# A change to a kernel

A Trainium2 kernel in Tile. Each change is traced through the code before it is run; then its result is given, and at the end why.

## The inputs

From the reference program:

~~~python
D_MODEL = 1024
BATCH = 1
SEQ = 2048
DEPTH = 1
EPS = 1e-6
D_FF = 4 * D_MODEL
M_HEADS = 4
M_DV = D_MODEL // 8
M_DQK = M_DV // 2
M_CONV = 5
M_CHUNK = 128
A_HEADS = 4
A_NOPE = D_MODEL // 8
A_ROPE = D_MODEL // 16
A_DV = D_MODEL // 8
A_DH = A_NOPE + A_ROPE
Q_LORA = D_MODEL // 4
KV_LORA = D_MODEL // 8
ROPE_THETA = 10000.0
Q_BLOCK = 128
M_QK_W = M_HEADS * M_DQK
M_V_W = M_HEADS * M_DV
N_GATES = 4 * M_HEADS
D_MIX = M_HEADS * M_DV + A_HEADS * A_DV
IN_WIDTHS = (M_QK_W, M_QK_W, M_V_W, M_V_W, N_GATES, Q_LORA, KV_LORA, A_ROPE)
D_IN = M_QK_W * 2 + M_V_W * 2 + N_GATES + Q_LORA + KV_LORA + A_ROPE
kernel_name = "hybrid_mlstm_mla_encoder_layer"
_drawn_inputs = setup_inputs
def setup_inputs(seed: int = 0) -> dict:
    key = jax.random.key(seed)
    ks = jax.random.split(key, 24)
    f32 = jnp.float32
    def nrm(k, shape, scale):
        return jax.random.normal(k, shape, f32) * scale
    def gain(k, shape):
        return 1.0 + 0.02 * jax.random.normal(k, shape, f32)
    x = jax.random.normal(ks[0], (BATCH, SEQ, D_MODEL), f32)
    offset = jax.random.randint(ks[1], (BATCH, 1), 0, 1024, dtype=jnp.int32)
    positions = (jnp.arange(SEQ, dtype=jnp.int32)[None, :] + offset).astype(jnp.int32)
    gb = jax.random.normal(ks[2], (DEPTH, 4, M_HEADS), f32)
    forget_bias = 3.0 + jnp.linspace(0.0, 3.0, M_HEADS, dtype=f32)
    b_gates = jnp.stack([0.1 * gb[:, 0], forget_bias + 0.3 * gb[:, 1],
                         0.1 * gb[:, 2], forget_bias + 0.3 * gb[:, 3]], axis=1).reshape(DEPTH, N_GATES)
    return {
        "x": x,
        "positions": positions,
        "g_mix_norm": gain(ks[3], (DEPTH, D_MODEL)),
        "w_in": nrm(ks[4], (DEPTH, D_MODEL, D_IN), D_MODEL ** -0.5),
        "conv_w": nrm(ks[5], (DEPTH, M_CONV, 2 * M_QK_W), M_CONV ** -0.5),
        "conv_b": nrm(ks[6], (DEPTH, 2 * M_QK_W), 0.01),
        "b_gates": b_gates,
        "g_mlstm_out": gain(ks[7], (DEPTH, M_V_W)),
        "g_cq": gain(ks[8], (DEPTH, Q_LORA)),
        "g_ckv": gain(ks[9], (DEPTH, KV_LORA)),
        "w_uq": nrm(ks[10], (DEPTH, Q_LORA, A_HEADS * A_DH), Q_LORA ** -0.5),
        "w_ukv": nrm(ks[11], (DEPTH, KV_LORA, A_HEADS * (A_NOPE + A_DV)), KV_LORA ** -0.5),
        "g_q": gain(ks[12], (DEPTH, A_DH)),
        "g_k": gain(ks[13], (DEPTH, A_DH)),
        "w_out": nrm(ks[14], (DEPTH, D_MIX, D_MODEL), D_MIX ** -0.5),
        "g_ffn_norm": gain(ks[15], (DEPTH, D_MODEL)),
        "w_ff1": nrm(ks[16], (DEPTH, D_MODEL, D_FF), D_MODEL ** -0.5),
        "w_ff2": nrm(ks[17], (DEPTH, D_FF, D_MODEL), D_FF ** -0.5),
    }
def setup_inputs(seed=0):
    import zlib
    import numpy as np
    out = dict(_drawn_inputs(seed))
    spreads = {}
    factors = {'g_mix_norm': 4.007,
     'conv_b': 64.0,
     'g_mlstm_out': 36.046,
     'g_cq': 8.0,
     'g_ckv': 8.0,
     'g_q': 8.0,
     'g_k': 8.0,
     'g_ffn_norm': 9.071}
    for name, (base, spread) in spreads.items():
        noise = np.random.default_rng([zlib.crc32(name.encode()), seed]).standard_normal(out[name].shape)
        drawn = base * np.exp(spread * noise) if base else spread * noise
        out[name] = __import__('jax').numpy.asarray(drawn.astype(out[name].dtype))
    for name, factor in factors.items():
        out[name] = (out[name] * factor).astype(out[name].dtype)
    return out
~~~

## The kernel

This version passes the check below. Parts that the changes do not touch are left out, as marked.

~~~python
import math
from contextlib import ExitStack
import numpy as np
import concourse.bass as bass
from concourse import mybir
from concourse.masks import make_identity
F32 = mybir.dt.float32
F32R = mybir.dt.float32r
BF16 = mybir.dt.bfloat16
I32 = mybir.dt.int32
AF = mybir.ActivationFunctionType
ALU = mybir.AluOpType
AX = mybir.AxisListType
PSUM = bass.MemoryType.PSUM
DRAM = bass.MemoryType.DRAM
P = 128
MR = 1.3
S = 2048
NT = S // P
D = 1024
KD = D // P
FF = 4096
NH = 4
DQK = 64
DV = 128
NOPE = 128
ROPE = 64
DH = NOPE + ROPE
EPS = 1e-6
SCALE = DH ** -0.5
CQ, CV, CO, CR = 0, 512, 1024, 1536
NR = 464
INV2PI = 1.0 / (2.0 * math.pi)
MAGIC = 12582912.0
PI2A, PI2B, PI2C = 6.28125, 1.93500518798828125e-3, 3.019915981956752864e-7
PIMAX = 3.1415925
class Ctx:
    pass
def split(nc, hi, lo, src, g=None):
    if g is None:
        nc.scalar.copy(hi, src)
        nc.vector.tensor_tensor(lo, src, hi.bitcast(F32), op=ALU.subtract)
    else:
        nc.scalar.activation(hi, src, AF.Copy, scale=g)
        nc.vector.scalar_tensor_tensor(lo, src, g, hi.bitcast(F32), op0=ALU.mult, op1=ALU.subtract)
def rsqrt(c, out, ms, n):
    nc = c.nc
    nc.gpsimd.tensor_scalar(out, ms, EPS, None, op0=ALU.add)
    nc.gpsimd.tensor_tensor(out, out, c.mhalf[:, :n], op=ALU.pow)
def mm3(nc, out, ah, al, bh, bl, first, last):
    nc.tensor.matmul(out, ah, bh, start=first, stop=False)
    nc.tensor.matmul(out, ah, bl, start=False, stop=False)
    nc.tensor.matmul(out, al, bh, start=False, stop=last)
def consts(c, ctx):
    nc, tc = c.nc, c.tc
    pool = c.const = ctx.enter_context(tc.tile_pool(name="const", bufs=1, reuse_waits="tile"))
    c.ident = pool.tile([P, P], F32, name="ident")
    make_identity(nc, c.ident)
    c.rev = pool.tile([P, P], F32, name="rev")
    nc.gpsimd.memset(c.rev, 0.0)
    nc.gpsimd.affine_select(c.rev, c.rev, pattern=[[1, P]], compare_op=ALU.not_equal,
                            fill=1.0, base=-(P - 1), channel_multiplier=1)
    c.mhalf = pool.tile([P, 16], F32, name="mhalf")
    nc.vector.memset(c.mhalf, -0.5)
    c.vec = pool.tile([P, 48], F32, name="vec")
    c.G = pool.tile([P, 4, NH, NT], F32, name="G")
def scratch(c, ctx):
    tc = c.tc
    dr = ctx.enter_context(tc.tile_pool(name="scratch", bufs=1, space=DRAM))
    c.d_qkT = dr.tile([4, P, S], F32, name="d_qkT")
    c.d_k = dr.tile([S, 256], F32, name="d_k")
    c.d_v = dr.tile([S, 512], F32, name="d_v")
    c.d_sg = dr.tile([S, 512], F32, name="d_sg")
    c.d_qn = dr.tile([NH, P, S], F32, name="d_qn")
    c.d_kn = dr.tile([NH, P, S], F32, name="d_kn")
    c.d_qr = dr.tile([NH, ROPE, S], F32, name="d_qr")
    c.d_kr = dr.tile([NH, ROPE, S], F32, name="d_kr")
    c.d_va = dr.tile([S, 512], F32, name="d_va")
    c.d_ya = dr.tile([S, 512], F32, name="d_ya")
    c.d_yb = dr.tile([NH, P, S], F32, name="d_yb")
    c.d_gs = dr.tile([P, 2], F32, name="d_gs")
    c.d_mp = dr.tile([8, NT], F32, name="d_mp")
    c.d_M = dr.tile([P, P], F32, name="d_M")
    c.d_in = dr.tile([P, P], F32, name="d_in")
    c.d_dec = dr.tile([P, 1], F32, name="d_dec")
    c.d_C = dr.tile([NT - 1, P, 2, DV + 1], F32, name="d_C")
    c.d_rd = dr.tile([NH * NT // 2, 2, P], F32, name="d_rd")
    c.d_x1 = dr.tile([S // 2, D], F32, name="d_x1")
def bcast(ap, n):
    return ap.unsqueeze(0).to_broadcast((n, ap.shape[0]))
def phase_a(c):
    nc, tc = c.nc, c.tc
    with ExitStack() as st:
        ent = st.enter_context
        def pool(name, bufs, side="left", **kw):
            return ent(tc.tile_pool(name=name, bufs=bufs, side=side, reuse_waits="tile", **kw))
# ... lines 97 to 109 left out
        def load_x(t):
            xt = xp.tile([P, D], F32, name="xt")
            nc.sync.dma_start(xt, c.x[t * P:(t + 1) * P, :])
            return xt
        def prep(t, xt, hh, hl):
            junk = ep.tile([P, D], BF16, name="xjunk", bufs=1)
            ms = sp.tile([P, 1], F32, name="xms")
            nc.scalar.activation(junk, xt, AF.Square, scale=D ** -0.5, accum_out=ms)
            r = sp.tile([P, 1], F32, name="xr")
            rsqrt(c, r, ms, 1)
            nc.vector.tensor_scalar(xt, xt, r, None, op0=ALU.mult)
            tt = t % 4
            for g in range(2):
                pt = psT.tile([P, 4, P], F32, name="pt")
# ... lines 124 to 127 left out
        def load_w(c0, n):
            res = []
            for k in range(KD):
                raw = rp.tile([P, 512], F32, name="raw")
                nc.sync.dma_start(raw[:, :n], c.w_in[k * P:(k + 1) * P, c0:c0 + n])
                wh = wp.tile([P, 512], F32R, name="wh")
                wl = wp.tile([P, 512], F32R, name="wl")
                split(nc, wh[:, :n], wl[:, :n], raw[:, :n], gmix[:, k:k + 1])
                res.append((wh, wl))
            return res
        xts = {0: load_x(0), 1: load_x(1)}
        rows = kp.tile([64, P], F32, name="rows")
# ... lines 140 to 146 left out
        posi = kp.tile([NT, P], I32, name="posi")
        nc.scalar.dma_start(posi, c.pos.rearrange("(t p) -> t p", p=P))
        pt = psT.tile([P, 4, P], F32, name="pt")
# ... lines 150 to 155 left out
        gq = kp.tile([P, DH], F32, name="gq")
        nc.scalar.dma_start(gq, bcast(c.g_q, P))
        gk = kp.tile([P, DH], F32, name="gk")
        nc.scalar.dma_start(gk, bcast(c.g_k, P))
        gmo = gp.tile([P, 512], F32, name="gmo")
        nc.scalar.dma_start(gmo, bcast(c.g_mout, P))
        bg = gp.tile([P, 16], F32, name="bg")
        nc.scalar.dma_start(bg, bcast(c.b_gates, P))
        cb8 = gp.tile([P, 4], F32, name="cb8")
        ivf = kp.tile([P, 32], F32, name="ivf")
        nc.scalar.dma_start(ivf, bcast(c.inv_freq, P))
        cos = kp.tile([P, NT, 32], F32, name="cos")
        sin = kp.tile([P, NT, 32], F32, name="sin")
        def rope_tables():
            ang = ep.tile([P, 512], F32, name="zc")
            kk = ep.tile([P, 512], F32, name="ot")
            posr = kp.tile([NT, P], F32, name="posr")
            nc.vector.tensor_copy(posr, posi)
            pt = psT.tile([P, 4, P], F32, name="pt")
            nc.tensor.transpose(pt[:, 0, :NT], posr, c.ident[:NT, :NT])
            posf = kp.tile([P, NT], F32, name="posf")
# ... lines 177 to 180 left out
            nc.vector.tensor_scalar(kk, ang, INV2PI, MAGIC, op0=ALU.mult, op1=ALU.add)
            nc.vector.tensor_scalar(kk, kk, MAGIC, None, op0=ALU.subtract)
            for cst in (PI2A, PI2B, PI2C):
                nc.vector.scalar_tensor_tensor(ang, kk, -cst, ang, op0=ALU.mult, op1=ALU.add)
            r2 = ep.tile([P, 512], F32, name="acc", bufs=1)
# ... lines 186 to 188 left out
            for src, dst in ((ang, sin), (r2, cos)):
                nc.vector.tensor_scalar(src, src, PIMAX, -PIMAX, op0=ALU.min, op1=ALU.max)
                nc.scalar.activation(dst.rearrange("p t f -> p (t f)"), src, AF.Sin)
            nc.vector.tensor_scalar(cw[:, 0:2], cw[:, 0:2], 0.125, None, op0=ALU.mult)
            nc.vector.tensor_copy(cb8, cb)
            nc.vector.tensor_scalar(cb8[:, 0:2], cb8[:, 0:2], 0.125, None, op0=ALU.mult)
        wuqh = [kp.tile([P, 768], F32R, name=f"wuqh{k}") for k in range(2)]
        wuql = [kp.tile([P, 768], F32R, name=f"wuql{k}") for k in range(2)]
        wukh = kp.tile([P, 1024], F32R, name="wukh")
        wukl = kp.tile([P, 1024], F32R, name="wukl")
        def load_wu():
            for k in range(2):
                for j in range(2):
                    raw = rp.tile([P, 512], F32, name="raw")
                    cs = slice(j * 384, (j + 1) * 384)
                    nc.sync.dma_start(raw[:, :384], c.w_uq[k * P:(k + 1) * P, cs])
                    split(nc, wuqh[k][:, cs], wuql[k][:, cs], raw[:, :384], gcq[:, k:k + 1])
            for j in range(2):
                raw = rp.tile([P, 512], F32, name="raw")
                cs = slice(j * 512, (j + 1) * 512)
                nc.sync.dma_start(raw, c.w_ukv[:, cs])
                split(nc, wukh[:, cs], wukl[:, cs], raw, gcq[:, 2:3])
        def z_nat(hts, tl, w, n):
            hh, hl = hts[tl // 4]
            ts = slice((tl % 4) * P, (tl % 4 + 1) * P)
            pz = psZ.tile([P, 512], F32, name="pz")
            for k in range(KD):
                mm3(nc, pz[:, :n], hh[:, k, ts], hl[:, k, ts], w[k][0][:, :n], w[k][1][:, :n],
                    k == 0, k == KD - 1)
            return pz
        def rest(t, hts, w):
            pz = z_nat(hts, t % 8, w, NR)
            for half, ci in ((0, t), (2, NT - 1 - t)):
                nc.vector.tensor_tensor(
                    c.G[:, half:half + 2, :, ci],
                    pz[:, half * 4:half * 4 + 8].rearrange("p (a h) -> p a h", a=2),
                    bg[:, half * 4:half * 4 + 8].rearrange("p (a h) -> p a h", a=2), op=ALU.add)
            zr = zp.tile([P, 448], F32, name="zr")
            nc.scalar.copy(zr, pz[:, 16:NR])
            return zr
        def rope(dst, src, t, nh, tmp):
            cc = cos[:, t, :].unsqueeze(1).unsqueeze(1).to_broadcast((P, nh, 2, 32))
            ss = sin[:, t, :].unsqueeze(1).unsqueeze(1).to_broadcast((P, nh, 2, 32))
            s4 = src.rearrange("p h (a f) -> p h a f", a=2)
            d4 = dst.rearrange("p h (a f) -> p h a f", a=2)
            a, b = tmp
            nc.vector.tensor_tensor(a, s4, cc, op=ALU.mult)
            nc.vector.tensor_tensor(b, s4, ss, op=ALU.mult)
            nc.vector.tensor_tensor(d4[:, :, 0, :], a[:, :, 0, :], b[:, :, 1, :], op=ALU.subtract)
            nc.vector.tensor_tensor(d4[:, :, 1, :], a[:, :, 1, :], b[:, :, 0, :], op=ALU.add)
        mla_env = {}
        def mla_a1(t, zr):
            junk = mp.tile([P, 256], BF16, name="mjunk1")
            ms3 = sp.tile([P, 3], F32, name="ms3")
            for i, (a, b) in enumerate(((0, 256), (256, 384), (384, 448))):
                den = (256, 128, DH)[i]
                nc.scalar.activation(junk[:, :b - a], zr[:, a:b], AF.Square, scale=den ** -0.5,
                                     accum_out=ms3[:, i:i + 1])
            r2 = sp.tile([P, 2], F32, name="r2")
            rsqrt(c, r2, ms3[:, 0:2], 2)
            cn = mp.tile([P, 384], F32, name="cn")
            nc.vector.tensor_scalar(cn[:, 0:256], zr[:, 0:256], r2[:, 0:1], None, op0=ALU.mult)
            nc.vector.tensor_scalar(cn[:, 256:384], zr[:, 256:384], r2[:, 1:2], None, op0=ALU.mult)
            pt = psT.tile([P, 4, P], F32, name="pt")
            for k in range(3):
                nc.tensor.transpose(pt[:, k, :], cn[:, k * P:(k + 1) * P], c.ident)
            ch = mp.tile([P, 3, P], F32R, name="cTh", bufs=2)
            cl = mp.tile([P, 3, P], F32R, name="cTl", bufs=2)
            split(nc, ch, cl, pt[:, 0:3, :])
            mla_env[t] = [zr, ms3, ch, cl]
        def mla_a2(t):
            zr, ms3, ch, cl = mla_env[t]
            pk, pq = [], []
            for j in range(2):
                o = psM.tile([P, 512], F32, name="pm")
# ... lines 264 to 266 left out
            for j in range(2):
                o = psM.tile([P, 512], F32, name="pm")
# ... lines 269 to 273 left out
            ms8 = sp.tile([P, 8], F32, name="ms8")
            junk = mp.tile([P, 256], BF16, name="mjunk2")
            qs = [pq[h // 2][:, (h % 2) * DH:(h % 2 + 1) * DH] for h in range(NH)]
            ks = [pk[h // 2][:, (h % 2) * 256:(h % 2) * 256 + NOPE] for h in range(NH)]
            for h in range(NH):
                nc.scalar.activation(junk[:, :NOPE], ks[h], AF.Square, scale=DH ** -0.5,
                                     accum_out=ms8[:, 4 + h:5 + h])
            for h in range(NH):
                nc.scalar.activation(junk[:, :DH], qs[h], AF.Square, scale=DH ** -0.5,
                                     accum_out=ms8[:, h:h + 1])
            nc.gpsimd.tensor_scalar(ms8[:, 4:8], ms8[:, 4:8], ms3[:, 2:3], None, op0=ALU.add)
            r8 = sp.tile([P, 8], F32, name="r8")
            rsqrt(c, r8, ms8, 8)
            mla_env[t] = [zr, pk, qs, ks, r8]
        def mla_b1(t):
            tok = slice(t * P, (t + 1) * P)
            zr, pk, qs, ks, r8 = mla_env[t]
            vn = mp.tile([P, NH, DV], F32, name="vn")
# ... lines 292 to 295 left out
            kpe = mp.tile([P, 1, ROPE], F32, name="kpe")
            kpr = mp.tile([P, 1, ROPE], F32, name="kpr")
            ta = mp.tile([P, NH, 2, 32], F32, name="ta")
            tb = mp.tile([P, NH, 2, 32], F32, name="tb")
            nc.vector.tensor_tensor(kpe[:, 0, :], zr[:, 384:448], gk[:, NOPE:], op=ALU.mult)
            rope(kpr, kpe, t, 1, (ta[:, 0:1], tb[:, 0:1]))
            kn = mp.tile([P, NH, NOPE], F32, name="kn")
            kr = mp.tile([P, NH, ROPE], F32, name="kr")
            qn = mp.tile([P, NH, DH], F32, name="qn")
            qr = mp.tile([P, NH, ROPE], F32, name="qr")
# ... lines 306 to 314 left out
        def mla_b2(t):
            tok = slice(t * P, (t + 1) * P)
            kn, kr, qn, qr = mla_env.pop(t)
            kT = mp.tile([P, NH, P], F32, name="kT")
            pt = psT.tile([P, 4, P], F32, name="pt")
# ... lines 320 to 323 left out
            qT = mp.tile([P, NH, P], F32, name="qT")
            pt = psT.tile([P, 4, P], F32, name="pt")
# ... lines 326 to 329 left out
            rT = mp.tile([P, 4, P], F32, name="rT")
            pt = psT.tile([P, 4, P], F32, name="pt")
# ... lines 332 to 341 left out
        carry = gp.tile([P, 4, 4], F32, name="carry")
        def z_qk(j, ch, hts, w):
            hh, hl = hts[j % 2]
            pz = psZ.tile([P, 512], F32, name="pz")
# ... lines 346 to 349 left out
            zc = ep.tile([P, 520], F32, name="zc")
# ... lines 351 to 361 left out
            acc = ep.tile([P, 520], F32, name="acc", bufs=1)
# ... lines 363 to 366 left out
            sg = ep.tile([P, 520], F32, name="sg", bufs=1)
            nc.scalar.activation(sg[:, :n], acc[:, :n], AF.Sigmoid, bias=cb[:, ch:ch + 1],
                                 scale=8.0 if ch < 2 else 1.0)
            ot = ep.tile([P, 520], F32, name="ot")
            nc.vector.scalar_tensor_tensor(ot[:, :n], acc[:, :n], cb8[:, ch:ch + 1], sg[:, :n],
# ... lines 372 to 375 left out
            if ch >= 2:
                pt = psT.tile([P, 4, P], F32, name="pt")
                for i in range(4):
                    nc.tensor.transpose(pt[:, i, :], ot[:, i * P:(i + 1) * P], c.ident)
                kt = ep.tile([P, 4, P], F32, name="kt", bufs=1)
# ... lines 381 to 388 left out
                if last:
                    pt = psT.tile([P, 4, P], F32, name="pt")
                    nc.tensor.transpose(pt[0:2, 0, :], ot[:, 512:514], c.ident)
                    k2 = ep.tile([2, P], F32, name="k2", bufs=1)
                    nc.scalar.copy(k2, pt[0:2, 0, :])
                    nc.sync.dma_start(c.d_k[S - 2:S, cs], k2)
        def z_v(t, hts, w):
            pz = z_nat(hts, t % 8, w, 512)
            o = ep.tile([P, 512], F32, name="vo")
            nc.vector.tensor_copy(o, pz)
            nc.sync.dma_start(c.d_v[t * P:(t + 1) * P, :], o)
        def z_o(t, hts, w):
            pz = z_nat(hts, t % 8, w, 512)
            o = ep.tile([P, 512], F32, name="vo")
            nc.scalar.activation(o, pz, AF.Sigmoid)
            nc.vector.tensor_tensor(o, o, gmo, op=ALU.mult)
            nc.sync.dma_start(c.d_sg[t * P:(t + 1) * P, :], o)
        def new_ht():
            return hp.tile([P, KD, 512], F32R, name="hh"), hp.tile([P, KD, 512], F32R, name="hl")
        def prep_t(t, hts):
            if t % 4 == 0:
                hts.append(new_ht())
            xt = xts.pop(t, None)
            if xt is None:
                xt = load_x(t)
            prep(t, xt, *hts[t % 8 // 4])
# ... lines 415 to 456 left out
                        z_o(t0 + i, hts, w)
            hts = nxt
            if half == 0:
                w = wn
def gate_tables(c, ctx):
    pool = ctx.enter_context(c.tc.tile_pool(name="gate_tables", bufs=1, side="right", reuse_waits="tile"))
    c.gn = pool.tile([P, 3, P], F32, name="gn")
    c.dec = pool.tile([P, 4, NT], F32, name="decb")
def mlstm_prelude(c, psM):
    nc, tc = c.nc, c.tc
    H = P // 2
    with ExitStack() as st:
        pool = st.enter_context(tc.tile_pool(name="g_sb", bufs=1, reuse_waits="tile"))
        def bank():
            return psM.tile([P, 512], F32, name="pm")
        def sb(name, shape=(P, P)):
            return pool.tile(list(shape), F32, name=name)
        pg = bank()[:, 0:256].rearrange("p (a t) -> p a t", a=2)
        for j in range(2):
            nc.tensor.matmul(pg[0:H, j, :], c.G[:, j], c.ident, start=True, stop=True)
            nc.tensor.matmul(pg[H:P, j, :], c.G[:, 2 + j], c.rev, start=True, stop=True)
        f, li, e, w, ln, d = sb("f"), sb("li"), sb("e"), sb("w"), sb("ln"), sb("d")
        nc.vector.tensor_copy(li, pg[:, 0, :])
        nc.vector.tensor_copy(f, pg[:, 1, :])
        nc.scalar.activation(e, f, AF.Abs)
        nc.scalar.activation(e, e, AF.Exp, scale=-1.0)
        nc.vector.tensor_scalar(w, e, 1.0, None, op0=ALU.add)
        nc.scalar.activation(ln, w, AF.Ln)
        nc.vector.tensor_scalar(d, w, 1.0, None, op0=ALU.subtract)
        nc.vector.tensor_tensor(d, e, d, op=ALU.subtract)
        nc.vector.reciprocal(w, w)
        nc.vector.tensor_tensor(d, d, w, op=ALU.mult)
        nc.vector.tensor_tensor(ln, ln, d, op=ALU.add)
        nc.vector.scalar_tensor_tensor(f, f, 0.0, ln, op0=ALU.min, op1=ALU.subtract)
        b, u, cu, gs = sb("b"), sb("u"), sb("cu"), sb("gs", (P, 2))
        nc.vector.tensor_tensor_scan(b, f, f, 0.0, op0=ALU.add, op1=ALU.bypass)
        nc.vector.tensor_tensor(u, li, b, op=ALU.subtract)
        nc.vector.tensor_tensor_scan(cu, u, u, -3.0e38, op0=ALU.max, op1=ALU.bypass)
        nc.vector.tensor_copy(gs[:, 0:1], b[:, P - 1:P])
        nc.vector.tensor_copy(gs[:, 1:2], cu[:, P - 1:P])
        nc.sync.dma_start(c.d_gs, gs)
        g8 = sb("g8", (8, NT, 2))
        nc.sync.dma_start(g8, c.d_gs.rearrange("(r c) a -> r c a", c=NT))
        m8 = sb("m8", (8, NT + 1))
        nc.vector.memset(m8[:, 0:1], 0.0)
        nc.vector.tensor_tensor_scan(m8[:, 1:NT + 1], g8[:, :, 1], g8[:, :, 0], 0.0,
                                     op0=ALU.max, op1=ALU.add)
        nc.sync.dma_start(c.d_mp, m8[:, 0:NT])
        mp = sb("mp", (P, 1))
        nc.sync.dma_start(mp, c.d_mp.rearrange("r (c o) -> (r c) o", o=1))
        M, it, gd, nl, dec = sb("M"), sb("it"), sb("gd"), sb("nl", (P, 1)), sb("dec", (P, 1))
        nc.vector.tensor_scalar(M, cu, mp, None, op0=ALU.max)
        nc.vector.tensor_scalar(nl, M[:, P - 1:P], -1.0, None, op0=ALU.mult)
        nc.scalar.activation(w, u, AF.Exp, bias=nl)
        nc.scalar.activation(it, M, AF.Exp, scale=-1.0, bias=mp)
        nc.vector.tensor_tensor(gd, b, M, op=ALU.add)
        nc.scalar.activation(gd, gd, AF.Exp, scale=-1.0)
        nc.scalar.activation(dec, mp, AF.Exp, bias=nl)
        nc.sync.dma_start(c.d_dec, dec)
        for par in range(2):
            nc.sync.dma_start(
                c.dec[par * 64:(par + 1) * 64],
                c.d_dec.rearrange("(a p c) o -> p o a c", p=2, c=NT)[par].to_broadcast((64, 4, NT)))
        x1, x2 = sb("x1", (P, 3, P)), sb("x2", (P, 2, P))
        p2 = bank()[:, 0:256].rearrange("p (a t) -> p a t", a=2)
        for j, t in enumerate((M, it)):
            nc.tensor.transpose(p2[:, j, :], t, c.ident)
        nc.vector.tensor_copy(x2, p2)
        p1 = bank()[:, 0:384].rearrange("p (a t) -> p a t", a=3)
        for j, t in enumerate((u, w, gd)):
            nc.tensor.transpose(p1[:, j, :], t, c.ident)
        nc.vector.tensor_copy(x1, p1)
        p3 = bank()[:, 0:192].rearrange("p (a t) -> p a t", a=3)
        nc.tensor.matmul(p3, c.rev, x1[:, :, H:P], start=True, stop=True)
        nc.vector.tensor_copy(c.gn[:, :, 0:H], x1[:, :, 0:H])
        nc.vector.tensor_copy(c.gn[:, :, H:P], p3)
        p4 = bank()[0:H, 0:256].rearrange("p (a t) -> p a t", a=2)
        for j in range(2):
            nc.tensor.matmul(p4[:, j, :], x2[:, j, H:P], c.rev, start=True, stop=True)
        rv = sb("rv", (H, 2, P))
        nc.vector.tensor_copy(rv, p4)
        for j, (t, dd) in enumerate(((M, c.d_M), (it, c.d_in))):
            nc.sync.dma_start(dd[0:H, :], t[0:H, :])
            nc.sync.dma_start(dd[H:P, :], rv[:, j, :])
def mlstm_steps(c, pool, ps):
    nc = c.nc
    H = 64
    UN, WN, GD = 0, 1, 2
    state = {}
    qzs = []
    for i in range(2):
        qz = pool.tile([P, 2, 2, P], F32, name=f"qz{i}", bufs=1)
        nc.gpsimd.memset(qz, 0.0)
        qzs.append(qz)
    def sb(name, shape, bufs=1):
        return pool.tile([P] + list(shape), F32, name=name, bufs=bufs)
    def cols(kind, d, ci):
        return c.gn[:, kind, d * 64:(d + 1) * 64].rearrange("p (h c) -> p h c", c=NT)[:, :, ci]
    def load_v(ch):
        v1 = sb("v1", (NH, DV + 1), bufs=2)
        nc.gpsimd.memset(v1[:, :, DV:DV + 1], 1.0)
        nc.sync.dma_start(v1[:, :, 0:DV],
                          c.d_v[ch * P:(ch + 1) * P, :].rearrange("t (h d) -> t h d", d=DV))
        return v1
    def k_nat(ch):
        kn = sb("knat", (NH, DQK), bufs=2)
        nc.sync.dma_start(kn.rearrange("p h d -> p (h d)"), c.d_k[ch * P:(ch + 1) * P, :])
        return kn
    def update(d, ci, kn, v1):
        kw = sb("kw", (NH, DQK))
        nc.vector.tensor_tensor(kw, kn, cols(WN, d, ci).unsqueeze(2).to_broadcast((P, NH, DQK)),
                                op=ALU.mult)
        pS = ps.tile([P, 512], F32, name="pm")
        pv = pS[:, 0:258].rearrange("p (a n) -> p a n", a=2)
        for h in range(NH):
            nc.tensor.matmul(pv[(h % 2) * H:(h % 2 + 1) * H, h // 2, :], kw[:, h, :], v1[:, h, :],
                             start=True, stop=True)
        new = sb(f"C{d}", (2, DV + 1), bufs=2)
        old = state.get(d)
        if old is None:
            nc.vector.tensor_copy(new, pv)
        else:
            for p in range(2):
                nc.vector.scalar_tensor_tensor(new[:, p, :], old[:, p, :],
                                               c.dec[:, 2 * d + p, ci:ci + 1],
                                               pv[:, p, :], op0=ALU.mult, op1=ALU.add)
        state[d] = new
        return new
    def bw_step(ch):
        def go():
            v1 = load_v(ch)
            new = update(1, NT - 1 - ch, k_nat(ch), v1)
            nc.sync.dma_start(c.d_C[ch - 1], new)
        return go
    def chunk(ch):
        cis = (ch, NT - 1 - ch)
        env = {}
        def head():
            tok = slice(ch * P, (ch + 1) * P)
            qz = env["qz"] = qzs[ch % 2]
            for par in range(2):
                r = slice(par * H, (par + 1) * H)
                nc.sync.dma_start(qz[r, :, par, :], c.d_qkT[0:2, r, tok].rearrange("c p t -> p c t"))
            kT = env["kT"] = sb("kT", (2, P), bufs=2)
            nc.sync.dma_start(kT, c.d_qkT[2:4, :, tok].rearrange("c p t -> p c t"))
            env["v1"] = load_v(ch)
            sg = env["sg"] = sb("sgt", (512,), bufs=2)
            nc.sync.dma_start(sg, c.d_sg[tok, :])
            if ch < NT - 1:
                env["kn"] = k_nat(ch)
                Cb = env["Cb"] = sb("Cb", (2, DV + 1), bufs=2)
                nc.sync.dma_start(Cb, c.d_C[ch])
            mb, ib = [], []
            for d in range(2):
                m = sb(f"mb{d}", (NH, P), bufs=2)
                rows = c.d_M[d * 64:(d + 1) * 64, :].rearrange("(h c) t -> c h t", c=NT)[cis[d]]
                nc.sync.dma_start(m, rows.unsqueeze(0).to_broadcast((P, NH, P)))
                mb.append(m)
                if (d == 0 and ch == 0) or (d == 1 and ch == NT - 1):
                    ib.append(None)
                    continue
                i = sb(f"ib{d}", (2, P), bufs=2)
                for par in range(2):
                    rows = c.d_in[d * 64:(d + 1) * 64, :].rearrange(
                        "(a p c) t -> p c a t", p=2, c=NT)[par, cis[d]]
                    nc.sync.dma_start(i[par * H:(par + 1) * H],
                                      rows.unsqueeze(0).to_broadcast((H, 2, P)))
                ib.append(i)
            for d in range(2):
                un = cols(UN, d, cis[d])
                for h in range(NH):
                    nc.vector.tensor_scalar(mb[d][:, h, :], mb[d][:, h, :], un[:, h:h + 1], 0.0,
                                            op0=ALU.subtract, op1=ALU.max)
                nc.scalar.activation(mb[d], mb[d], AF.Exp, scale=-1.0)
                sgn = 1 if d == 0 else -1
                nc.gpsimd.affine_select(mb[d], mb[d], pattern=[[0, NH], [sgn, P]],
                                        compare_op=ALU.is_ge, fill=0.0, base=0,
                                        channel_multiplier=-sgn)
                if ib[d] is not None:
                    z = sb(f"iz{d}", (2, 2, P))
                    nc.vector.tensor_tensor(z, qz, ib[d].unsqueeze(2).to_broadcast((P, 2, 2, P)),
                                            op=ALU.mult)
                    ib[d] = z
            env["mb"], env["ib"] = mb, ib
        def scores():
            qz, kT, mb = env["qz"], env["kT"], env["mb"]
            pq = ps.tile([P, 512], F32, name="pm")
            for p in range(2):
                nc.tensor.matmul(pq[:, p * 256:(p + 1) * 256], kT[:, p, :], qz[:, p],
                                 start=True, stop=True)
            for d in range(2):
                nc.vector.tensor_tensor(mb[d], pq.rearrange("p (h t) -> p h t", h=NH), mb[d],
                                        op=ALU.mult)
        def outputs(d):
            def go():
                v1, mb, ib = env["v1"], env["mb"], env["ib"]
                C = state.get(0) if d == 0 else env.get("Cb")
                num = env[f"num{d}"] = sb(f"num{d}", (NH, DV + 1))
                for p in range(2):
                    pn = ps.tile([P, 512], F32, name="pm")
                    for par in range(2):
                        h = 2 * p + par
                        o = pn[:, par * 129:(par + 1) * 129]
                        nc.tensor.matmul(o, mb[d][:, h, :], v1[:, h, :], start=True, stop=C is None)
                        if C is not None:
                            nc.tensor.matmul(o, ib[d][:, p, par, :], C[:, p, :], start=False, stop=True)
                    nc.scalar.copy(num[:, 2 * p:2 * p + 2, :].rearrange("p h d -> p (h d)"),
                                   pn[:, 0:258])
                if d == 0 and ch < NT - 1:
                    update(0, ch, env["kn"], v1)
            return go
        def finish():
            n0, n1, sg = env["num0"], env["num1"], env["sg"]
            rd = sb("rd", (2, NH))
            for d, n in enumerate((n0, n1)):
                nc.scalar.activation(rd[:, d, :], n[:, :, DV], AF.Abs)
                nc.vector.tensor_tensor(rd[:, d, :], rd[:, d, :], cols(GD, d, cis[d]), op=ALU.max)
            nc.vector.reciprocal(rd, rd)
            ms = sb("hms", (NH,))
            rr = sb("hrr", (NH,))
            junk = pool.tile([P, DV], BF16, name="hjunk", bufs=1)
            for h in range(NH):
                nc.vector.tensor_scalar(n0[:, h, 0:DV], n0[:, h, 0:DV], rd[:, 0, h:h + 1], None,
                                        op0=ALU.mult)
                nc.vector.scalar_tensor_tensor(n0[:, h, 0:DV], n1[:, h, 0:DV], rd[:, 1, h:h + 1],
                                               n0[:, h, 0:DV], op0=ALU.mult, op1=ALU.add)
                nc.scalar.activation(junk, n0[:, h, 0:DV], AF.Square, scale=DV ** -0.5,
                                     accum_out=ms[:, h:h + 1])
            rsqrt(c, rr, ms, NH)
            for h in range(NH):
                nc.vector.scalar_tensor_tensor(sg[:, h * DV:(h + 1) * DV], n0[:, h, 0:DV],
                                               rr[:, h:h + 1], sg[:, h * DV:(h + 1) * DV],
                                               op0=ALU.mult, op1=ALU.mult)
            nc.sync.dma_start(c.d_ya[ch * P:(ch + 1) * P, :], sg)
        return [head, scores, outputs(0), outputs(1), finish]
    steps = [[bw_step(ch)] for ch in range(NT - 1, 0, -1)]
    for ch in range(NT):
        steps.append(chunk(ch))
    return steps
def attention(c, with_mlstm=True):
    nc, tc = c.nc, c.tc
    with ExitStack() as st:
        ent = st.enter_context
        def pool(name, bufs, side="left", **kw):
            return ent(tc.tile_pool(name=name, bufs=bufs, side=side, reuse_waits="tile", **kw))
        gate_tables(c, st)
        kp = pool("k_sb", 6, "right")
        qp = pool("q_sb", 2, "right")
        rp = pool("k_raw", 2, "right")
        psT = pool("c_psT", 2, space=PSUM)
        psV = pool("c_psV", 1, space=PSUM)
        psM = pool("c_psM", 1, space=PSUM)
        psS = pool("c_psS", 4, space=PSUM)
        pp = pool("p_sb", 2)
        vp = pool("v_sb", 4)
        tp = pool("pt_sb", 6)
        yp = pool("y_sb", 2)
        kraw = {}
        def load_k(h, j):
            ks = slice(j * 512, (j + 1) * 512)
            raw = rp.tile([P, 512], F32, name="knraw")
            nc.sync.dma_start(raw, c.d_kn[h, :, ks])
            rr = rp.tile([P, 512], F32, name="krraw")
            for b in range(2):
                nc.sync.dma_start(rr[b * ROPE:(b + 1) * ROPE, :], c.d_kr[h, :, ks])
            kraw[h, j] = raw, rr
        def split_k(h, j):
            raw, rr = kraw.pop((h, j))
            kh = kp.tile([P, 512], F32R, name="kh")
            kl = kp.tile([P, 512], F32R, name="kl")
            split(nc, kh, kl, raw)
            rh = kp.tile([P, 512], F32R, name="rh")
            rl = kp.tile([P, 512], F32R, name="rl")
            split(nc, rh, rl, rr)
            return kh, kl, rh, rl
        def load_v(h, j):
            raw = rp.tile([P, 4, DV], F32, name="vraw", bufs=1)
            nc.sync.dma_start(raw, c.d_va[j * 512:(j + 1) * 512, h * DV:(h + 1) * DV].rearrange(
                "(k p) d -> p k d", p=P))
            vh = vp.tile([P, 4, DV], F32R, name="vh")
            vl = vp.tile([P, 4, DV], F32R, name="vl")
            split(nc, vh, vl, raw)
            return vh, vl
        def load_q(h, j):
            qs = slice(j * 512, (j + 1) * 512)
            raw = rp.tile([P, 512], F32, name="qnraw", bufs=1)
            nc.sync.dma_start(raw, c.d_qn[h, :, qs])
            qh = qp.tile([P, 512], F32R, name="qh")
            ql = qp.tile([P, 512], F32R, name="ql")
            split(nc, qh, ql, raw)
            raw = rp.tile([P, 512], F32, name="qrraw", bufs=1)
            for b in range(2):
                nc.sync.dma_start(raw[b * ROPE:(b + 1) * ROPE, :], c.d_qr[h, :, qs])
            qr = qp.tile([P, 512], F32R, name="qr")
            nc.scalar.copy(qr, raw)
            nc.vector.tensor_tensor(qr[ROPE:P, :], raw[ROPE:P, :], qr[ROPE:P, :].bitcast(F32),
                                    op=ALU.subtract)
            return qh, ql, qr
        K, V, Q, pts, rbs, ps_, pvs = {}, {}, {}, {}, {}, {}, {}
        def score_chunk(n, j):
            h, i = divmod(n, NT)
            qh, ql, qr = Q[h, i // 4]
            qs = slice((i % 4) * P, (i % 4 + 1) * P)
            if j == 0:
                ps_[n] = [yp.tile([P, 4], F32, name="mx", bufs=3)]
            o = psS.tile([P, 512], F32, name="ps")
            ps_[n].append(o)
            kh, kl, rh, rl = K[h, j]
            nc.tensor.matmul(o, qh[:, qs], kh, start=True, stop=False)
            nc.tensor.matmul(o, qh[:, qs], kl, start=False, stop=False)
            nc.tensor.matmul(o, ql[:, qs], kh, start=False, stop=False)
            nc.tensor.matmul(o, qr[:, qs], rh, start=False, stop=False)
            nc.tensor.matmul(o, qr[:, qs], rl, start=False, stop=True)
            nc.vector.tensor_reduce(ps_[n][0][:, j:j + 1], o, axis=AX.X, op=ALU.max)
        def softmax(n):
            mx, *chunks = ps_.pop(n)
            nm = yp.tile([P, 1], F32, name="nm", bufs=3)
            nc.vector.tensor_reduce(nm, mx, axis=AX.X, op=ALU.max)
            nc.vector.tensor_scalar(nm, nm, -SCALE, None, op0=ALU.mult)
            p = pp.tile([P, 4, 512], F32, name="p")
            dn = yp.tile([P, 4], F32, name="dn", bufs=3)
            for j in range(4):
                nc.scalar.activation(p[:, j, :], chunks[j], AF.Exp, bias=nm, scale=SCALE,
                                     accum_out=dn[:, j:j + 1])
            b = n // 2
            if n % 2 == 0:
                rbs[b] = yp.tile([P, 2], F32, name="rd2", bufs=3)
            rd = rbs[b]
            nc.vector.tensor_reduce(rd[:, n % 2:n % 2 + 1], dn, axis=AX.X, op=ALU.add)
            if n % 2 == 1:
                nc.vector.reciprocal(rd, rd)
                dd = c.d_rd[b]
                nc.sync.dma_start(dd.rearrange("a p -> p a"), rd)
                rb = yp.tile([P, 256], F32, name="rb")
                nc.sync.dma_start(rb, bcast(dd.rearrange("a p -> (a p)"), P))
                rbs[b] = rb
            return p
        def transpose_group(n, p, j):
            a = n % 2
            if a == 0:
                pts[n // 2, j] = (tp.tile([P, 4, 256], F32R, name="pth"),
                                  tp.tile([P, 4, 256], F32R, name="ptl"))
            pt = psT.tile([P, 4, P], F32, name="ptp")
            for k in range(4):
                nc.tensor.transpose(pt[:, k, :], p[:, j, k * P:(k + 1) * P], c.ident)
            th, tl = pts[n // 2, j]
            split(nc, th[:, :, a * P:(a + 1) * P], tl[:, :, a * P:(a + 1) * P], pt)
        def pv(b, g):
            h, blk = divmod(b, NT // 2)
            if g == 0:
                pvs[b] = psV.tile([P, 256], F32, name="pv")
            o = pvs[b]
            for j in (2 * g, 2 * g + 1):
                th, tl = pts.pop((b, j))
                vh, vl = V[h, j]
                for k in range(4):
                    mm3(nc, o, vh[:, k, :], vl[:, k, :], th[:, k, :], tl[:, k, :],
                        j == 0 and k == 0, j == 3 and k == 3)
            if g == 1:
                y = yp.tile([P, 256], F32, name="y")
                nc.vector.tensor_tensor(y, o, rbs.pop(b), op=ALU.mult)
                nc.sync.dma_start(c.d_yb[h, :, blk * 256:(blk + 1) * 256], y)
        Q[0, 0] = load_q(0, 0)
        for j in range(4):
            load_k(0, j)
            K[0, j] = split_k(0, j)
        work = []
        if with_mlstm:
            mlstm_prelude(c, psM)
            lp = pool("l_sb", 1)
            for s in mlstm_steps(c, lp, psM):
                work.extend(s)
        total, done = len(work), 0
        N = NH * NT
        prev = None
        for n in range(N + 2):
            h, i = divmod(n, NT)
            if n < N and i % 4 == 1:
                hq, jq = (h, i // 4 + 1) if i < 12 else (h + 1, 0)
                if hq < NH:
                    Q[hq, jq] = load_q(hq, jq)
            if i == 0 and h < NH:
                for j in range(2):
                    V[h, j] = load_v(h, j)
            for j in range(4):
                if n < N:
                    score_chunk(n, j)
                if h < NH and i == 0 and h > 0 and j < 2:
                    K[h, j + 2] = split_k(h, j + 2)
                if prev is not None:
                    for jj in ((0,), (1,), (2, 3), ())[j]:
                        transpose_group(n - 1, prev, jj)
            if h < NH - 1:
                if i in (7, 9):
# ... lines 851 to 864 left out
def phase_d(c):
    nc, tc = c.nc, c.tc
    NHT = NT // 2
    with ExitStack() as st:
        ent = st.enter_context
        hp = ent(tc.tile_pool(name="d_h", bufs=2, reuse_waits="tile"))
        ap = ent(tc.tile_pool(name="d_acc", bufs=NHT, reuse_waits="tile"))
        sp = ent(tc.tile_pool(name="d_s", bufs=2, reuse_waits="tile"))
        psT = ent(tc.tile_pool(name="d_psT", bufs=2, space=PSUM, reuse_waits="tile"))
        def norm_T(xt, xs, hh, hl, tt):
            ms = sp.tile([P, 1], F32, name="nms")
            r = sp.tile([P, 1], F32, name="nr")
            nc.scalar.activation(xs, xt, AF.Square, scale=D ** -0.5, accum_out=ms)
            rsqrt(c, r, ms, 1)
            nc.vector.tensor_scalar(xs, xt, r, None, op0=ALU.mult)
            for g in range(2):
                pt = psT.tile([P, 4, P], F32, name="dpt")
                for k in range(4):
                    nc.tensor.transpose(pt[:, k, :], xs[:, (4 * g + k) * P:(4 * g + k + 1) * P], c.ident)
                split(nc, hh[:, 4 * g:4 * g + 4, tt * P:(tt + 1) * P],
                      hl[:, 4 * g:4 * g + 4, tt * P:(tt + 1) * P], pt)
        acc = {}
        hts = []
        with ExitStack() as s1:
            ent = s1.enter_context
            wp = ent(tc.tile_pool(name="o_w", bufs=1, reuse_waits="tile"))
            rp = ent(tc.tile_pool(name="o_raw", bufs=2, reuse_waits="tile"))
            yp = ent(tc.tile_pool(name="o_y", bufs=2, reuse_waits="tile"))
            psO = ent(tc.tile_pool(name="o_ps", bufs=4, space=PSUM, reuse_waits="tile"))
            wo = []
            for k in range(KD):
                wh = wp.tile([P, D], F32R, name=f"woh{k}")
                wl = wp.tile([P, D], F32R, name=f"wol{k}")
                for j in range(2):
                    raw = rp.tile([P, 512], F32, name="oraw")
# ... lines 900 to 903 left out
            def load_y(t):
                tok = slice(t * P, (t + 1) * P)
                ya = yp.tile([P, 512], F32, name="ya")
                nc.sync.dma_start(ya, c.d_ya[tok, :])
                yb = yp.tile([P, NH, P], F32, name="yb")
                nc.sync.dma_start(yb, c.d_yb[:, :, tok].rearrange("k p t -> p k t"))
                xt = yp.tile([P, D], F32, name="xo")
                nc.sync.dma_start(xt, c.x[tok, :])
                yh = yp.tile([P, 8, P], F32R, name="yh")
                yl = yp.tile([P, 8, P], F32R, name="yl")
                pt = psT.tile([P, 4, P], F32, name="dpt")
# ... lines 915 to 920 left out
            for t in range(NT):
# ... lines 922 to 924 left out
                po = [psO.tile([P, 512], F32, name="po") for _ in range(2)]
# ... lines 926 to 930 left out
                if t < NHT:
                    x1 = acc[t] = ap.tile([P, D], F32, name="acc")
# ... lines 933 to 937 left out
                if t < NHT:
                    if t % 4 == 0:
                        hts.append((hp.tile([P, KD, 512], F32R, name="h2h"),
                                    hp.tile([P, KD, 512], F32R, name="h2l")))
# ... lines 942 to 944 left out
        with ExitStack() as s2:
            ent = s2.enter_context
            w1p = ent(tc.tile_pool(name="f_w1", bufs=12, reuse_waits="tile"))
            w2p = ent(tc.tile_pool(name="f_w2", bufs=3, reuse_waits="tile"))
            rp = ent(tc.tile_pool(name="f_raw", bufs=1, reuse_waits="tile"))
            up = ent(tc.tile_pool(name="f_u", bufs=3, reuse_waits="tile"))
            tp = ent(tc.tile_pool(name="f_t", bufs=2, reuse_waits="tile"))
            psU = ent(tc.tile_pool(name="f_psU", bufs=3, space=PSUM, reuse_waits="tile"))
            psD = ent(tc.tile_pool(name="f_psD", bufs=3, space=PSUM, reuse_waits="tile"))
            NC = FF // 256
            def load_w(f):
                r1 = rp.tile([P, KD, 256], F32, name="w1raw")
                nc.sync.dma_start(r1, c.w1[:, f * 256:(f + 1) * 256].rearrange("(k p) n -> p k n", p=P))
                w1 = []
                for k in range(KD):
                    wh = w1p.tile([P, 256], F32R, name="w1h")
                    wl = w1p.tile([P, 256], F32R, name="w1l")
                    split(nc, wh, wl, r1[:, k, :], c.gffn[:, k:k + 1])
                    w1.append((wh, wl))
                r2 = rp.tile([P, 2, D], F32, name="w2raw")
                nc.sync.dma_start(r2, c.w2[f * 256:(f + 1) * 256, :].rearrange("(a p) n -> p a n", p=P))
                w2 = []
                for a in range(2):
                    wh = w2p.tile([P, D], F32R, name="w2h")
                    wl = w2p.tile([P, D], F32R, name="w2l")
# ... lines 970 to 972 left out
            def ffn1(tb, w1):
                hh, hl = hts[tb]
                uh = up.tile([P, 2, 512], F32R, name="uh")
                ul = up.tile([P, 2, 512], F32R, name="ul")
                for a in range(2):
                    cs = slice(a * P, (a + 1) * P)
                    pu = psU.tile([P, 512], F32, name="pu")
# ... lines 980 to 982 left out
                    r = tp.tile([P, 512], F32, name="r")
                    nc.scalar.activation(r, pu, AF.Relu)
                    nc.vector.scalar_tensor_tensor(r, pu, 0.0, r, op0=ALU.max, op1=ALU.mult)
                    split(nc, uh[:, a, :], ul[:, a, :], r)
                return uh, ul
            def ffn2(half, tb, f, u, w2):
                uh, ul = u
                for tt in range(4):
                    t = tb * 4 + tt
                    ts = slice(tt * P, (tt + 1) * P)
                    pd = [psD.tile([P, 512], F32, name="pd") for _ in range(2)]
# ... lines 994 to 1004 left out
            def start_half1():
                hts.clear()
                for t in range(NHT):
                    if t % 4 == 0:
                        hts.append((hp.tile([P, KD, 512], F32R, name="h2h"),
                                    hp.tile([P, KD, 512], F32R, name="h2l")))
                    xt = tp.tile([P, D], F32, name="xn", bufs=1)
                    xs = tp.tile([P, D], F32, name="xns", bufs=1)
                    nc.sync.dma_start(xt, c.d_x1[t * P:(t + 1) * P, :])
                    norm_T(xt, xs, hts[t // 4][0], hts[t // 4][1], t % 4)
            def load_acc(tb):
                for t in range(tb * 4, tb * 4 + 4):
                    acc[t] = ap.tile([P, D], F32, name="acc")
                    nc.sync.dma_start(acc[t], c.d_x1[t * P:(t + 1) * P, :])
# ... lines 1019 to 1033 left out
def build(tc, aps, out):
    c = Ctx()
    c.nc, c.tc, c.out = tc.nc, tc, out
    for k, v in aps.items():
        setattr(c, k, v)
    with ExitStack() as st:
        consts(c, st)
        scratch(c, st)
        phase_a(c)
        attention(c)
        phase_d(c)
_NAMES = dict(x="x", pos="positions", g_mix="g_mix_norm", w_in="w_in", conv_w="conv_w", conv_b="conv_b",
# ... lines 1046 to 1048 left out
def kernel(**inputs):
# ... lines 1050 to 1056 left out
    for k, a in host.items():
        arrays[f"in_{k}"] = a
        aps[k] = nc.dram_tensor(f"in_{k}", a.shape, mybir.dt.from_np(a.dtype), kind="ExternalInput").ap()
    out = nc.dram_tensor("out_x", (S, D), F32, kind="ExternalOutput").ap()
# ... lines 1061 to 1065 left out
~~~

## The check

Each version is built for the chip and then run in the instruction-level simulator with its race detector on. The run must end, and the outputs must be finite and agree with the reference within bounds. A version can fail by a data race, a semaphore race, a deadlock, NaN or inf, wrong values, a read of memory that it has not written, or a refusal by the build. The simulator fills memory that was never written with NaN and refuses most reads of bytes that still belong to an earlier tile. Tile gives a tile its slot at its first write; tiles of one tag take their slots in the order in which the code first writes them, while other ready work may be reordered; a deadlock over slots is found when the kernel is built. The race detector takes semaphore waits and drains, with what follows from them, as order. Queue order serves between TensorE's matmuls and transposes, except in the row-tile case below; on another engine it does not order a compute instruction's write after an earlier compute instruction's read, whatever the distance. It also counts as data races, when nothing orders them, two engines on one PSUM bank and 32-partition quadrant, reads included; two matmuls from different row tiles of one tiling mode into one bank and quadrant; and two Pool instructions in which different Q7 cores both read or both write the same 16 partitions, the cores being counted from each operand's start partition. A wait on an engine's compute instruction covers its earlier compute instructions. Most reads of SBUF or PSUM bytes last written under another tensor's name are refused, padding included.

## Change 1, to the kernel above

~~~diff
--- before.py
+++ after.py
@@ -625,9 +625,8 @@
             for d in range(2):
                 un = cols(UN, d, cis[d])
                 for h in range(NH):
-                    nc.vector.tensor_scalar(mb[d][:, h, :], mb[d][:, h, :], un[:, h:h + 1], 0.0,
-                                            op0=ALU.subtract, op1=ALU.max)
-                nc.scalar.activation(mb[d], mb[d], AF.Exp, scale=-1.0)
+                    nc.scalar.activation(mb[d][:, h, :], mb[d][:, h, :], AF.Exp, scale=-1.0,
+                                         bias=un[:, h:h + 1])
                 sgn = 1 if d == 0 else -1
                 nc.gpsimd.affine_select(mb[d], mb[d], pattern=[[0, NH], [sgn, P]],
                                         compare_op=ALU.is_ge, fill=0.0, base=0,
@@ -676,8 +675,7 @@
             rr = sb("hrr", (NH,))
             junk = pool.tile([P, DV], BF16, name="hjunk", bufs=1)
             for h in range(NH):
-                nc.vector.tensor_scalar(n0[:, h, 0:DV], n0[:, h, 0:DV], rd[:, 0, h:h + 1], None,
-                                        op0=ALU.mult)
+                nc.scalar.activation(n0[:, h, 0:DV], n0[:, h, 0:DV], AF.Copy, scale=rd[:, 0, h:h + 1])
                 nc.vector.scalar_tensor_tensor(n0[:, h, 0:DV], n1[:, h, 0:DV], rd[:, 1, h:h + 1],
                                                n0[:, h, 0:DV], op0=ALU.mult, op1=ALU.add)
                 nc.scalar.activation(junk, n0[:, h, 0:DV], AF.Square, scale=DV ** -0.5,
~~~

### Trace

1. The diff has two hunks.
   - `head()`: for each `d` and each of the 4 heads, the VectorE subtract-and-max on `mb[d][:, h, :]` ([128,128]), plus one whole-tile `AF.Exp` with scale -1, becomes one ScalarE Exp per head with `bias=un[:, h:h + 1]`. It touches tags `mb0`/`mb1` and reads `c.gn`.
   - `finish()`: the VectorE scaling of `n0[:, h, 0:DV]` by `rd[:, 0, h:h + 1]` becomes a ScalarE `AF.Copy` with that operand as scale. It touches `num0` and `rd`.
   - Neither hunk changes tags, slots, PSUM tiles, DMAs or hand-written semaphores.

2. Operand legality, hunk 1. `un = cols(UN, d, cis[d])` is [128, 4] with element step 16, and `un[:, h:h + 1]` is [128,1] fp32 in SBUF. The Trainium skill's ScalarE page gives func(scale*in+bias) with bias as a per-partition pointer. `mlstm_prelude` fills all 128 columns of `c.gn` under that name, in two copies, before the steps. The operand is legal and written.

3. Algebra on kept elements. The old value is exp(-max(M_t - u_s, 0)) and the new one is exp(u_s - M_t). `M` is the max of `cu` (the running maximum of u) and `mp`, so for a source s at or before t in scan order, M_t >= u_s and the clamp is idle. With d=0 the select keeps t - s >= 0; with d=1 it keeps s - t >= 0, matching the reversed tables. Kept values therefore agree up to rounding.

4. Do the discarded elements matter? At ch=0, d=0, row s=127, column t=0 the exponent is u_127 - M_0, which nothing holds at or below zero any more. The removed `op1=ALU.max` with 0.0 was the line bounding it, and it capped every Exp result at 1. `affine_select` runs only after the Exp has written.

5. Size of that exponent. `u = li - b`, with b the running sum of log-sigmoid forget gates over 128 tokens. `g_mix_norm` is scaled by 4.007 and `w_in` has spread D^-0.5, so gate pre-activations have spread near 4. Head 0's forget bias is near 3.
   - Mean softplus of N(-3, 4): 4*0.301 - 3*0.227 = 0.52, plus about 0.12 from the bend, or about 0.65 per token.
   - Over 128 tokens b falls by about 83, with a spread of roughly 17 between chunks.
   - Early M_t is a few units, through `mp` or the first u; late li peaks add a similar amount.
   - fp32 exp overflows above 88.7, so head 0 has a sizeable chance in each of its 32 chunk-direction tables. An overflow somewhere is close to certain. Head 1, at about 55 per chunk, overflows less often.

6. What becomes of inf? The Exp writes inf into `mb[d]` in SBUF. For a middle chunk, ch=8, the following `nc.gpsimd.affine_select(... fill=0.0 ...)` replaces the masked half. If it selects, as its name says, zeros reach `scores()` and no inf*0 forms in the product with `pq`. The final output could then remain finite, but inf has already appeared in an instruction's result on the way. The Trainium skill does not say that exp clips below inf on overflow; it says the result for +Inf input is +Inf and that a saturation cubic covers large inputs.

7. Ordering, hunk 1. The mb DMA is followed by four ScalarE in-place writes on disjoint 128-column pieces, then the Pool select over the whole tile. Tile derives the waits between these accesses from the accesses to `mb[d]`, so removing the VectorE step leaves DMA-to-ScalarE and ScalarE-to-Pool edges. No race appears.

8. Hunk 2. `rd` comes from VectorE `reciprocal`, and `n0` from `nc.scalar.copy` out of `pn`. Copy with a [128,1] scale has the form used in `split`. Copy reads and writes the same [128,128] piece, then VectorE combines it in place and ScalarE squares it; these are cross-engine accesses to one tile that Tile orders. Column DV, read by `AF.Abs`, is untouched. The product is the same, so this hunk closes clean.

9. Weighing. Ordering, space and operands hold, and kept values agree. The one fault is the lost clamp: masked entries of head 0 exceed exp's range for these inputs and write inf before the select. Against it stands the select, which can hide the inf from the output; a check looking only at outputs would then pass it. The forecast is an inf caught on the way, at the Exp in `head()`.

Verdict before the run: it produces NaN or inf (chance of passing: 29 in 100).

### Result

The version produced NaN or inf.

~~~text
NonfiniteError: dt.float32@mb0_6138_set:[[512, 128], [1, 128]]_acted has 73 nonfinite elements, 0.445556640625%
~~~

## Trying a fix

Steps 4 and 5 found this fault: without the clamp, Exp runs before the mask. The message names `mb0`, the d=0 table, after an activation; 73 nonfinite of 16384 elements, 0.4456%, is one head's 128 by 128 piece. Masking must precede Exp, for both directions.

~~~diff
--- before.py
+++ after.py
@@ -625,11 +625,11 @@
             for d in range(2):
                 un = cols(UN, d, cis[d])
+                sgn = 1 if d == 0 else -1
+                nc.gpsimd.affine_select(mb[d], mb[d], pattern=[[0, NH], [sgn, P]],
+                                        compare_op=ALU.is_ge, fill=1.0e30, base=0,
+                                        channel_multiplier=-sgn)
                 for h in range(NH):
                     nc.scalar.activation(mb[d][:, h, :], mb[d][:, h, :], AF.Exp, scale=-1.0,
                                          bias=un[:, h:h + 1])
-                sgn = 1 if d == 0 else -1
-                nc.gpsimd.affine_select(mb[d], mb[d], pattern=[[0, NH], [sgn, P]],
-                                        compare_op=ALU.is_ge, fill=0.0, base=0,
-                                        channel_multiplier=-sgn)
                 if ib[d] is not None:
                     z = sb(f"iz{d}", (2, 2, P))
~~~

Discarded entries enter Exp as about -1e30 and come out as 0, the old fill; kept entries have exponents at or below zero up to rounding. The select stays in place, so no tile or byte is added, and Tile orders DMA, Pool, ScalarE and VectorE through `mb[d]`. The remaining risks are Exp's handling of so negative an argument and a hidden fault in `finish()`; both look small. Chance of passing: 92 in 100.

The patched version passed the check.

The pass confirms the cure: masked entries get a finite fill before the Exp, so no overflow arises there for either `d` (not run on a chip). That masking must precede the Exp was too strict: the kernel before the change passes with the select after the Exp, because its clamp bounds the argument there. No order is added beyond need; the select and the Exp change places, and the first per-head Exp now waits for the whole-tile select. The ScalarE form of both hunks stays. The Copy in `finish()` passed with the rest, not alone. The code shows no other place to mend.

## Why change 1 failed

The deciding rule comes from the message: a nonfinite result of an activation fails the version, even if a later instruction would mask it. Before the change, `op0=ALU.subtract, op1=ALU.max` with 0.0 kept every Exp argument at or below zero, discarded entries included. Whether a chip's output would suffer is not settled: a true select would write 0.0 over the inf and leave the output right.

The trace in hindsight. The forecast was right, by the right cause. Steps 3 to 5 decided it. Recounted for head 0: mean 0.525 + 0.124 = 0.65 per token, 83 over 128 tokens; head 1 about 0.43, or 55. One number is off: step 5's "a spread of roughly 17 between chunks". The per-token variance is about 2.05 + 0.13 - 0.42 = 1.76, so the spread is about 1.33 × 11.3 = 15. The conclusion stands.

Step 6's doubt, whether an inf that the select would hide still fails, is settled by the message: it does. Step 6 leaned on the select's name for its semantics. Hunk 2, closed in step 8, is not what the message names, and the patched version passed with it unchanged.

To carry over. When a clamp before an Exp is dropped because it is idle on the entries kept, bound the argument on the entries the mask discards too, and see whether the mask comes before or after the Exp.
